# A change to a kernel

A Trainium2 kernel in raw Bass. Each change is traced through the code before it is run; then its result is given, and at the end why.

## The inputs

From the reference program:

~~~python
D_MODEL = 2048
BATCH = 1
SEQ = 512
DEPTH = 1
CHUNK = 64
HEAD_DIM = 128
SWA_Q_HEADS = 8
SWA_KV_HEADS = 2
SWA_GROUP = SWA_Q_HEADS // SWA_KV_HEADS
WINDOW = 128
WINDOW_CHUNKS = WINDOW // CHUNK
FOX_HEADS = 8
Q_BLOCK = 128
ROPE_THETA = 10000.0
D_FF = ((8 * D_MODEL // 3 + 255) // 256) * 256
EPS = 1e-6
NEG_INF = -1e30
SWA_Q_W = SWA_Q_HEADS * HEAD_DIM
SWA_KV_W = SWA_KV_HEADS * HEAD_DIM
FOX_W = FOX_HEADS * HEAD_DIM
IN_WIDTHS = (SWA_Q_W, SWA_KV_W, SWA_KV_W, FOX_W, FOX_W, FOX_W, FOX_HEADS, D_MODEL, D_MODEL)
IN_TOTAL = sum(IN_WIDTHS)
kernel_name = 'hybrid_swa_sink_fox_swiglu_adaln_block'
_drawn_inputs = setup_inputs
def setup_inputs(seed: int = 0) -> dict:
    key = jax.random.key(seed)
    ks = jax.random.split(key, 20)
    L, D = DEPTH, D_MODEL
    def nrm(k, shape, scale):
        return jax.random.normal(k, shape, jnp.float32) * scale
    return {
        'x': nrm(ks[0], (BATCH, SEQ, D), 1.0),
        'c': nrm(ks[1], (BATCH, D), 1.0),
        'w_ada': nrm(ks[2], (L, D, 6 * D), 0.5 * D ** -0.5),
        'b_ada': nrm(ks[3], (L, 6 * D), 0.01),
        'norm1_w': 1.0 + nrm(ks[4], (L, D), 0.02),
        'w_in': nrm(ks[5], (L, D, IN_TOTAL), D ** -0.5),
        'b_forget': 1.0 + nrm(ks[6], (L, FOX_HEADS), 0.5),
        'swa_q_norm_w': 1.0 + nrm(ks[7], (L, HEAD_DIM), 0.02),
        'swa_k_norm_w': 1.0 + nrm(ks[8], (L, HEAD_DIM), 0.02),
        'swa_sinks': nrm(ks[9], (L, SWA_Q_HEADS), 0.5),
        'fox_q_norm_w': 1.0 + nrm(ks[10], (L, HEAD_DIM), 0.02),
        'fox_k_norm_w': 1.0 + nrm(ks[11], (L, HEAD_DIM), 0.02),
        'w_o_swa': nrm(ks[12], (L, SWA_Q_W, D), SWA_Q_W ** -0.5),
        'w_o_fox': nrm(ks[13], (L, FOX_W, D), FOX_W ** -0.5),
        'w_out': nrm(ks[14], (L, D, D), D ** -0.5),
        'norm2_w': 1.0 + nrm(ks[15], (L, D), 0.02),
        'w_ffn_in': nrm(ks[16], (L, D, 2 * D_FF), D ** -0.5),
        'w_ffn_out': nrm(ks[17], (L, D_FF, D), D_FF ** -0.5),
    }
def setup_inputs(seed=0):
    import zlib
    import numpy as np
    out = dict(_drawn_inputs(seed))
    spreads = {}
    factors = {'b_ada': 5.848,
     'norm1_w': 8.0,
     'swa_q_norm_w': 8.0,
     'swa_k_norm_w': 8.0,
     'swa_sinks': 8.0,
     'fox_q_norm_w': 8.0,
     'fox_k_norm_w': 8.0,
     'norm2_w': 8.0}
    for name, (base, spread) in spreads.items():
        noise = np.random.default_rng([zlib.crc32(name.encode()), seed]).standard_normal(out[name].shape)
        drawn = base * np.exp(spread * noise) if base else spread * noise
        out[name] = __import__('jax').numpy.asarray(drawn.astype(out[name].dtype))
    for name, factor in factors.items():
        out[name] = (out[name] * factor).astype(out[name].dtype)
    return out
~~~

## The kernel

This version passes the check below. Parts that the changes do not touch are left out, as marked.

~~~python
from contextlib import ExitStack
import numpy as np
import concourse.bass as bass
from concourse import mybir
P = 128
ALU = mybir.AluOpType
ACT = mybir.ActivationFunctionType
F32 = mybir.dt.float32
F32R = mybir.dt.float32r
D = 2048
S = 512
TB = S // P
KD = D // P
DH = 128
# ... lines 15 to 31 left out
UK = 4
UN = 2 * P
RING = 4
LEAD = 3
GK = 2
G_N = KD // GK
RG = (4, 4, 4, 2, 2)
RG0 = (0, 4, 8, 12, 14)
R_SLOTS = 3
# ... lines 41 to 45 left out
C_R, C_N, C_I = B_R + B_N * (B_I - 1) + B_LAST, 4, D // UN
D_R, D_N, D_I = C_R + C_N * C_I, 8, D // UN // 2
E_R = D_R + D_N * D_I
STEP = KD // UK
# ... lines 50 to 54 left out
C_U = B_U + B_N * (B_I - 1) + B_LAST
D_U = C_U + 2 * C_N * C_I
HB = 2 * P
BLOCKS = 7
# ... lines 59 to 65 stand in the diff
    table = []
    for s in range(PAIRS):
        for g in range(PG):
            table.append((0, g, s, PAIRS))
    for g in range(PG, FG):
        for s in range(PAIRS):
            table.append((1, g, s, PAIRS))
# ... lines 73 to 80 stand in the diff
LAST_C = len(CHUNKS) - 1
Q_BASE = [sum(7 * g[3] for g in GROUPS[:i]) for i in range(NG)]
S_BASE = [sum(g[3] for g in GROUPS[:i]) for i in range(NG)]
STEPS = [(i, idx, d) for i in range(NG) for idx in range(7) for d in range(GROUPS[i][3])]
RING2 = 3
def step_no(i, idx, d):
    return Q_BASE[i] + idx * GROUPS[i][3] + d
def done_no(i, idx):
    return step_no(i, idx, GROUPS[i][3] - 1) + 1
ROWS0 = P + 3 * S + 2 * P
CONST_W = ROWS0 + 2 * S + HQ
def shape_constants():
    half = DH // 2
# ... lines 94 to 108 left out
def build_block(nc, x, c, w_ada, b_ada, norm1_w, w_in, b_forget, swa_q_norm_w, swa_k_norm_w,
                swa_sinks, fox_q_norm_w, fox_k_norm_w, w_o_swa, w_o_fox, w_out, norm2_w,
                w_ffn_in, w_ffn_out, consts, out):
    with ExitStack() as ctx:
        def sem(name):
            return ctx.enter_context(nc.semaphore(name))
        T = 4 * S
        arena_base = (nc.sbuf_base + 31) // 32 * 32
        arena_bytes = nc.sbuf_usable_end - arena_base
        def at(name, offset, cols, dt=F32):
            assert offset + 4 * cols <= arena_bytes, (name, offset, cols)
            return nc.alloc_sbuf_tensor_at(name, [P, cols], dt, offset=arena_base + offset)
        H = 0
        STORE = H + 2 * KD * T
        RAW = STORE + 36 * T
        WHI = RAW + RING * 4 * UK * UN
        WLO = WHI + RING * 4 * UK * UN
        SMALL = WLO + RING * 4 * UK * UN
        ONES = SMALL + 2400
        FORGET = ONES + 4 * P
# ... lines 129 to 157 left out
        mov = at("mov", H, PAIRS * 2 * CW, F32R)
        blocks_of = [at("blocks0", STORE + 24 * T, 8 * HB), at("blocks1", STORE + 28 * T, 8 * HB)]
        ht = at("ht", STORE + 32 * T, 2 * S)
        q12 = [at("q12_0", STORE + 34 * T, 2 * HB, F32R), at("q12_1", FORGET + 9 * T, 2 * HB, F32R)]
        u_stage = at("u_stage", STORE + 28 * T, 2 * CW, F32R)
        w_sum = [at("w_sum0", WHI + 14 * T, 4 * HB), at("w_sum1", FORGET + 7 * T, 4 * HB)]
# ... lines 164 to 179 stand in the diff
        small_all = at("small_all", SMALL, (ONES - SMALL) // 4)
        small, o = {}, 0
        for name, cols in (("ident", P), ("ones", P), ("mod", 6 * KD), ("bada", 6 * KD), ("vec", 52),
# ... lines 183 to 189 left out
        ident, ones, mod, bada, vec = (small[n] for n in ("ident", "ones", "mod", "bada", "vec"))
# ... lines 191 to 230 left out
        bank = [ctx.enter_context(nc.psum_tensor(f"bank{b}", [P, S], F32)) for b in range(8)]
        x_fm = nc.dram_tensor("x_fm", [KD, P, S], F32).ap()
        gate_fm = nc.dram_tensor("gate_fm", [2 * KD, P, S], F32).ap()
        y_fm = nc.dram_tensor("y_fm", [KD, P, S], F32).ap()
        u_fm = nc.dram_tensor("u_fm", [FG, BLOCKS, P, S], F32).ap()
        y_tm = nc.dram_tensor("y_tm", [TB, P, D], F32).ap()
        g2_row = nc.dram_tensor("g2_row", [1, D], F32).ap()
        raw_landed = [sem(f"raw_landed{s}") for s in range(RING)]
# ... lines 239 to 242 left out
        x_landed = [sem(f"x_landed{t}") for t in range(TB)]
        ones_set, vecs_turned, vecs_copied, cact_done = (
            sem("ones_set"), sem("vecs_turned"), sem("vecs_copied"), sem("cact_done"))
        chunk_landed = [sem(f"chunk_landed{j}") for j in range(R_SLOTS)]
        weights_ready = sem("weights_ready")
        g_landed = [sem("g_landed0"), sem("g_landed1")]
        x_squared, r_root, r_ready, diag_ready = (
            sem("x_squared"), sem("r_root"), sem("r_ready"), sem("diag_ready"))
        x_turned, xt_copied, xt_dve, x_spilled, xn_ready, xn_copied = (
            sem("x_turned"), sem("xt_copied"), sem("xt_dve"), sem("x_spilled"), sem("xn_ready"), sem("xn_copied"))
# ... lines 253 to 273 left out
        xr_landed = [sem("xr_landed0"), sem("xr_landed1")]
# ... lines 275 to 277 left out
        e_raw = [sem(f"e_raw{n}") for n in range(RING)]
        sums_done, hi_p, hi_s, lo_p, lo_s = sem("sums_done"), sem("hi_p"), sem("hi_s"), sem("lo_p"), sem("lo_s")
        e_unit, prod_done = sem("e_unit"), sem("prod_done")
        h2_blocks, h2_comb, h2_hi, q_ready = sem("h2_blocks"), sem("h2_comb"), sem("h2_hi"), sem("q_ready")
        ev_act, ev_dve = sem("ev_act"), sem("ev_dve")
        t_ready, h2_hi_t = sem("t_ready"), sem("h2_hi_t")
        sg_done, u_mul, u_comb, u_hi_done, u_ready, u_stored = (
# ... lines 285 to 291 stand in the diff
        w_oa_k = w_o_swa[0].rearrange("(t p) n -> p t n", p=P)
        w_of_k = w_o_fox[0].rearrange("(t p) n -> p t n", p=P)
# ... lines 294 to 297 left out
        out_tb = out[0].rearrange("(t p) n -> t p n", p=P)
        def tile(t, n, width=S):
            if isinstance(n, int):
                return t[:, n * width:(n + 1) * width]
            return t[:, bass.ds(n * width, width)]
# ... lines 303 to 310 left out
        after = {id(a): b for a, b in zip((ph_a, ph_b, ph_c), (ph_b, ph_c, ph_d))}
# ... lines 312 to 351 left out
        def chunk(c):
            w = RG[c // STEP] * P
            slot = c % R_SLOTS * RING * UK * UN
# ... lines 355 to 381 left out
        FIRST_SLOT = {1: 0, 2: 1, 4: 0, 5: 1, 6: 0, 7: 1}
        FIRST_AFTER = {3: 0, 4: 1, 5: 2, 6: 4, 7: 5}
# ... lines 384 to 405 stand in the diff
            if what == "t":
                return sums_done, n + d + 1
            if what == "r":
                return sums_done, n + steps + (d + 1 if d < steps - 1 else steps)
            if what == "q":
                return sums_done, n + 2 * steps + d + 1
            return sums_done, n + 3 * steps + d + 1
        def evicted(i, idx):
            first = sum(1 for g in GROUPS if g[0] == 0)
            if i < first and idx < 3:
                return ev_act, 2 * (FG - PG) + 2 * (3 * i + idx + 1)
# ... lines 417 to 431 stand in the diff
        swa_blocks = [list(range(max(qb - 1, 0), qb + 1)) for qb in range(TB)]
        def starts(blocks):
# ... lines 434 to 444 left out
        def _(sp):
            sp.dma_start(ident[:], consts[:, 0:P]).then_inc(const_landed, 16)
# ... lines 447 to 462 left out
            def load_first(p):
                k0 = p * GK
# ... lines 465 to 504 left out
            def load_gates(i, n):
                for j in range(n):
                    split(B_R + B_N * i + j - RING)
                    c0 = G0 + (j // 4) * D + i * UN
# ... lines 509 to 530 left out
            for v, (part, g, s, steps) in enumerate(UNITS):
                if v >= RING:
                    sp.wait_ge(lo_p, v - RING + 1)
                    if v - RING >= V0:
                        sp.wait_ge(sums_done, 3 * (v - RING - V0 + 1))
                dst = e_raw_slot(v).rearrange("p (k n) -> p k n", k=2)
                for half, c0 in enumerate((DFF + g * HB, g * HB)):
                    sp.dma_start(dst[:, :, half * HB:(half + 1) * HB],
                                 w_fi_k[:, 2 * s:2 * s + 2, c0:c0 + HB]).then_inc(e_raw[v % RING], 16)
            def load_w(i, d, k, n, dst, got):
# ... lines 541 to 591 stand in the diff
                if ks[0] == 0:
                    pe.wait_ge(lo_done, r + 1)
                whi, wlo = unit(w_hi, slot), unit(w_lo, slot)
                for k in ks:
                    if ready is not None:
                        pe.wait_ge(ready, reads(k0 + k))
                    for t, b in enumerate(banks):
# ... lines 599 to 603 left out
                        mm = nc.tensor.matmul(bank[b][:], lhsT=wlo[:, cols], rhs=xh, start=False, stop=last_k)
                if ks[-1] == UK - 1:
                    mm.then_inc(unit_done, 1)
            def cols_of_step(s):
                pe.wait_ge(ada_summed, s + 3)
                pe.wait_ge(col_copied, s + 1)
                for t in range(2):
                    mm = nc.tensor.matmul(bank[4][:, t:t + 1], lhsT=ada_sum[:, t * P:(t + 1) * P],
# ... lines 612 to 839 left out
            def plain_unit(v, g, s):
# ... lines 841 to 843 left out
                for k in range(2):
                    for part in range(2):
                        for t in range(2):
# ... lines 847 to 858 left out
                            else:
# ... lines 860 to 864 left out
                                mm = nc.tensor.matmul(b[:], lhsT=wl, rhs=later[0], start=False, stop=last,
# ... lines 866 to 869 left out
            for v, (part, g, s, steps) in enumerate(UNITS):
# ... lines 871 to 879 left out
                pe.wait_ge(lo_s, v - V0 + 1)
                for idx, (bk, wb, qb) in enumerate(products):
# ... lines 882 to 884 left out
                    for t in range(2):
# ... lines 886 to 892 left out
                        mm = nc.tensor.matmul(dst, lhsT=wl, rhs=xh, start=False, stop=last, skip_group_check=True)
                    if last and idx < BLOCKS - 1:
# ... lines 895 to 902 stand in the diff
                        pe.wait_ge(ev_act, 2 * e + 1 + idx)
# ... lines 904 to 943 stand in the diff
                    x = piece(2 * d + s, u_piece)
# ... lines 945 to 951 stand in the diff
                        mm = nc.tensor.matmul(dst, lhsT=xl, rhs=tile(wh, s), start=False, stop=last, skip_group_check=True)
                mm.then_inc(e_unit, 1)
        @block.scalar
        def _(act):
            def split(ph, i, j, last):
                at_ = ahead(ph, i, j, last)
                if at_ is None:
                    return
                r, slot, use = numbers(*at_)
                act.wait_ge(raw_landed[slot], use * 32 + 32)
                act.wait_ge(unit_done, r - RING + 1)
                ws = numbers(at_[0], 0, at_[2])[0] % RING
                view = [unit(t, s) for t, s in ((w_raw, slot), (w_hi, ws))]
                nc.scalar.activation(view[1], view[0], ACT.Copy).then_inc(hi_done, 1)
# ... lines 966 to 1260 left out
            def evict(g):
# ... lines 1262 to 1265 left out
                nc.scalar.activation(blk(b0, 0, 2), bank[4][:], ACT.Copy).then_inc(ev_act, 1)
# ... lines 1267 to 1270 left out
            def u_high(g):
                act.wait_ge(u_comb, 3 * g + 3)
                if g == 0:
                    act.wait_ge(t_ready, PAIRS)
                else:
                    act.wait_ge(u_stored, 16 * g)
                nc.scalar.activation(u_stage[:].rearrange("p (b h n) -> p b h n", b=BLOCKS, h=2)[:, :, 0, :],
                                     blk(b0, 1, 7).rearrange("p (b n) -> p b n", b=BLOCKS), ACT.Copy).then_inc(u_hi_done, 1)
            def high_2(q):
# ... lines 1280 to 1287 stand in the diff
                    act.wait_ge(e_unit, NV + q - RING2 + 1)
                elif q == 1:
                    act.wait_ge(lo_s, NV - V0)
                else:
                    act.wait_ge(e_unit, NV - 2 if q == 0 else NV - 1)
                nc.scalar.activation(hi_ring[q % RING2][:], source[:], ACT.Copy).then_inc(hi_p, 1)
# ... lines 1294 to 1316 stand in the diff
            for s in range(PAIRS):
                high_p(2 * s + 2)
                if s + 1 < PAIRS:
# ... lines 1320 to 1348 left out
            for q, (i, idx, d) in enumerate(STEPS):
                if q >= RING2:
                    high_2(q)
                if q == RING2:
                    silu(FG - 1)
                if q == RING2 + 3:
# ... lines 1355 to 1362 stand in the diff
            def split(ph, i, j, last):
                at_ = ahead(ph, i, j, last)
                if at_ is None:
                    return
                r, slot, use = numbers(*at_)
# ... lines 1368 to 1370 left out
                v.tensor_tensor(lo, raw, hi.bitcast(F32), ALU.subtract).then_inc(lo_done, 1)
# ... lines 1372 to 1716 left out
            def evict(g, w):
# ... lines 1718 to 1731 left out
                v.tensor_tensor(c21, bank[3][:], c21, ALU.add).then_inc(ev_dve, 1)
                dve.wait_ge(e_unit, w + 1)
                dve.wait_ge(ev_dve, 7 * (g - PG) + 4)
                v.tensor_tensor(c12, bank[2][:], c12, ALU.subtract).then_inc(ev_dve, 1)
            def u_product(g):
                dve.wait_ge(ev_dve, 7 * (g - PG) + 6)
                for t in range(2):
                    dve.wait_ge(sg_done, 2 * g + t + 1)
                    dst = blk(b0, 2 - 2 * t, 2)
                    v.tensor_tensor(dst, blk(b0, 4 + 2 * t, 2), dst, ALU.mult).then_inc(u_mul, 1)
            def u_low(g):
                dve.wait_ge(u_hi_done, g + 1)
                stage = u_stage[:].rearrange("p (b h n) -> p b h n", b=BLOCKS, h=2)
                v.tensor_tensor(stage[:, :, 1, :], blk(b0, 1, 7).rearrange("p (b n) -> p b n", b=BLOCKS),
# ... lines 1746 to 1752 stand in the diff
            def form_t(i, d):
                dve.wait_ge(lo_p, NV + step_no(i, 0, d) + 1)
                dve.wait_ge(*y_landed_2(i, d))
# ... lines 1756 to 1801 stand in the diff
            low_p(1)
            h2_low(0)
            for s in range(PAIRS - 1):
# ... lines 1805 to 1831 left out
            for w in range(V0, NV):
# ... lines 1833 to 1860 left out
                g = ends(w - 4)
                if g is not None and 0 < g < FG:
# ... lines 1863 to 1874 stand in the diff
                if idx == 0 and d and q >= RING2:
                    form_t(i, d - 1)
# ... lines 1877 to 1885 left out
                if q == RING2 + 3:
                    u_low(FG - 1)
                if idx == 2:
# ... lines 1889 to 1900 stand in the diff
            g = nc.gpsimd
            pool.sem_inc(ada_summed, 2 + ADA0_STEPS)
# ... lines 1903 to 1912 left out
            def add_halves(s, accs, s_set):
                pool.wait_ge(ada_mac, s * (STEP * UK) + STEP * UK)
# ... lines 1915 to 1931 left out
            c0 = P + 2 * S
# ... lines 1933 to 1971 left out
            def residuals(i, last):
                for q in range(2):
                    pool.wait_ge(x2_done, 4 * i + 2 * q + 2)
                    pool.dma_start(xr[:, 2 * q * S:(2 * q + 2) * S].rearrange("p (k s) -> p k s", k=2),
                                   x_fm[bass.ds(4 * i + 2 * q, 2)].rearrange("k p s -> p k s")
                                   ).then_inc(xr_landed[q], 16)
                for q in range(2):
# ... lines 1979 to 1983 left out
                    pool.dma_start(y_fm[bass.ds(2 * d, 2)].rearrange("k p s -> p k s"),
                                   x2[:, bass.ds(2 * d * S, 2 * S)].rearrange("p (k s) -> p k s", k=2)
                                   ).then_inc(y_spilled, 16)
# ... lines 1987 to 2005 stand in the diff
                               u_stage[:].bitcast(F32).rearrange("p (b n) -> p b n", b=BLOCKS)).then_inc(u_stored, 16)
# ... lines 2007 to 2079 stand in the diff
def kernel(**inputs):
    import concourse.bacc as bacc
# ... lines 2082 to 2095 left out
~~~

## The check

Each version is built for the chip and then run in the instruction-level simulator with its race detector on. The run must end, and the outputs must be finite and agree with the reference within bounds. A version can fail by a data race, a semaphore race, a deadlock, NaN or inf, wrong values, a read of memory that it has not written, or a refusal by the build. The simulator fills memory that was never written with NaN and refuses most reads of bytes that still belong to an earlier tile.

## Change 1, to the kernel above

~~~diff
--- before.py
+++ after.py
@@ -59,7 +59,7 @@
 CW = BLOCKS * HB
 PAIRS = KD // 2
 FG = DFF // HB
-CHUNKS = (8, 8, 6)
+CHUNKS = (6, 8, 8)
 PG = 2
 V0 = PG * PAIRS
 def ffn_units():
@@ -73,8 +73,11 @@
     return table
 UNITS = ffn_units()
 NV = len(UNITS)
-assert sum(CHUNKS) == FG and CHUNKS[0] == PAIRS and all(n % 2 == 0 for n in CHUNKS)
-PRODUCTS = ((1, "b11", "a"), (3, "t", "c"), (5, "r", "a"), (2, "b21", "b"), (4, "q", "a"), (6, "b22", "c"), (0, "n", "a"))
+assert sum(CHUNKS) == FG and max(CHUNKS) == PAIRS and all(n % 2 == 0 for n in CHUNKS)
+PRODUCTS = ((1, "b11", "a"), (3, "t", "c"), (5, "r", "a"), (6, "b22", "c"), (4, "q", "a"), (2, "b21", "b"), (0, "n", "a"))
+Y11, Y22, Y12, Y21 = range(4)
+ADDED = {0: Y11, 1: Y22, 2: Y12, 3: Y12, 4: Y22, 5: Y11, 6: Y21}
+LAST_OF = {Y12: 3, Y22: 4, Y11: 5, Y21: 6}
 OG = D // (2 * S)
 GROUPS = [(c, n, sum(CHUNKS[:c]), CHUNKS[c] // 2) for c in range(len(CHUNKS)) for n in range(OG)]
 NG = len(GROUPS)
@@ -164,16 +167,14 @@
         w_slot = [at("w_slot0", WHI, 2 * CW, F32R), at("w_slot1", WHI + 7 * T, 2 * CW, F32R),
                   at("w_slot2", FORGET, 2 * CW, F32R)]
         xw = [at(f"xw{d}", RAW + 2 * d * T, 2 * S) for d in range(4)]
-        yw = [at(f"yw{d}", FORGET + (4 + 2 * d) * T if d < 3 else WHI, 2 * S) for d in range(4)]
-        zw = [at(f"zw{d}", (WHI + 2 * T, WHI + 4 * T, STORE + 24 * T, STORE + 26 * T)[d], 2 * S) for d in range(4)]
-        ww = [at(f"ww{d}", STORE + (32 + 2 * d) * T, 2 * S) for d in range(2)]
+        yw = [at(f"yw{d}", FORGET + (4 + 2 * d) * T if d < 3 else STORE + 24 * T, 2 * S) for d in range(4)]
+        zw = [at(f"zw{d}", WHI + 2 * d * T if d < 3 else STORE + 26 * T, 2 * S) for d in range(4)]
         hi_ring = [at(f"hi_ring{d}", (WHI + 8 * T, WHI + 12 * T, FORGET)[d], 2 * S, F32R) for d in range(RING2)]
         lo_ring = [at(f"lo_ring{d}", (WHI + 10 * T, WHI + 14 * T, FORGET + 2 * T)[d], 2 * S, F32R) for d in range(RING2)]
         y_t = [at(f"y_t{d}", (WHI + 6 * T, STORE + 28 * T, STORE + 30 * T)[d], 2 * S) for d in range(3)]
-        g2b = at("g2b", H + 42 * T, D)
-        x2t = [at(f"x2t{d}", H + (46 + 2 * d) * T, 2 * S) for d in range(4)]
-        scaled = at("scaled", H + 54 * T, 2 * S)
-        x2f = [at("x2f0", RAW + 6 * T, 2 * S), at("x2f1", WHI, 2 * S)]
+        x2f = at("x2f", STORE + 32 * T, 2 * S)
+        g2b = [at(f"g2b{d}", STORE + (34 + d) * T, S) for d in range(2)]
+        scaled = yw[0]
         xr = at("xr", STORE + 24 * T, 4 * S)
         sq2 = at("sq2", STORE + 28 * T, 2 * S)
         sumsq = at("sumsq", STORE + 30 * T, S)
@@ -285,7 +286,7 @@
             sem("sg_done"), sem("u_mul"), sem("u_comb"), sem("u_hi_done"), sem("u_ready"), sem("u_stored"))
         mov_landed = [sem(f"mov_landed{n}") for n in range(PAIRS)]
         y_landed = [sem(f"y_landed{n}") for n in range(3)]
-        mov_rest, y_stored, g2_moved = sem("mov_rest"), [sem(f"y_stored{n}") for n in range(3)], sem("g2_moved")
+        y_stored, g2_out, g2_got = [sem(f"y_stored{n}") for n in range(3)], sem("g2_out"), sem("g2_got")
         gate_mul, gated, last_steps, out_stored = sem("gate_mul"), sem("gated"), sem("last_steps"), sem("out_stored")
         w_in_k = w_in[0].rearrange("(t p) n -> p t n", p=P)
         w_ada_k = w_ada[0].rearrange("(t p) n -> p t n", p=P)
@@ -384,22 +385,22 @@
         NORM_BANKS = (0, 1, 2, 3, 5, 6, 7)
         COLS_AMONG = {3: 1, 7: 2, 10: 3, 13: 4}
         FILL = (18, 4, 7, 0, 0)
-        TOKENS = (TB // 2, 0, TB // 2, 0)
-        Y_COLS = (0, 1, 1, 0)
+        TOKENS = {Y11: TB // 2, Y22: 0, Y12: TB // 2, Y21: 0}
+        Y_COLS = {Y11: 0, Y22: 1, Y12: 1, Y21: 0}
         PAIR_A, PAIR_B, PAIR_C = ((7, 0), (3, 2)), (5, 1), (6, 4)
         def pair(i, name):
             return {"a": PAIR_A[i % 2], "b": PAIR_B, "c": PAIR_C}[name]
         def piece(s, q):
             return mov[:, s * 2 * CW + q * 2 * HB:s * 2 * CW + (q + 1) * 2 * HB]
         def x_landed_2(i, d):
-            return e_raw[d], 32 * NV // RING + 16 * (i + 1)
+            before = sum(1 for g in GROUPS[:i] if g[3] > d)
+            return e_raw[d], 32 * NV // RING + 16 * (before + 1)
         def y_landed_2(i, d):
-            return raw_landed[d], 32 * ((D_U + 2 * D_N * D_I) // RING) + 16 * (i + 1)
-        def z_landed_2(i, d):
-            return x_landed[d], 16 * (i + 2)
-        def w_landed_2(i, d):
-            m = S_BASE[i] + d
-            return g_landed[m % 2], 32 * (G_N // 2) + 16 * (m // 2 + 1)
+            before = sum(1 for g in GROUPS[:i] if g[3] > d)
+            return raw_landed[d], 32 * ((D_U + 2 * D_N * D_I) // RING) + 16 * (before + 1)
+        def z_landed_2(i, d, half):
+            before = sum(1 for g in GROUPS[:i] if g[3] > d)
+            return x_landed[d], 16 * (2 * before + half + 2)
         def formed(i, what, d):
             n = 3 * (NV - V0) + 4 * S_BASE[i]
             steps = GROUPS[i][3]
@@ -417,15 +418,33 @@
             if i < first:
                 return ev_dve, 7 * (FG - PG) + 2 * (4 * i + idx - 2)
             return ev_dve, 7 * (FG - PG) + 2 * (4 * first + 7 * (i - first) + idx + 1)
-        def y_place(r, dram):
-            i, e = divmod(r, 4)
+        def y_place(i, e, dram):
             n0 = (GROUPS[i][1] * 2 + Y_COLS[e]) * S
             return dram[TOKENS[e]:TOKENS[e] + 2, :, n0:n0 + S].rearrange("t p n -> p t n")
-        def landed_no(r):
-            return 16 * (r // 3 - (3, 3, 2)[r % 3] + 1)
-        def gated_no(r):
-            m = r - 4 * (NG - OG)
-            return m + 1 if m < 4 * OG - 2 else {4 * OG - 1: 4 * OG - 1, 4 * OG - 2: 4 * OG}[m]
+        def y_slot(i, e):
+            if e in (Y12, Y21):
+                return 2, 2 * i + (e == Y21)
+            return (i + (e == Y22)) % 2, i
+        def y_at(i, e):
+            return y_t[y_slot(i, e)[0]]
+        def y_free(i, e):
+            slot, use = y_slot(i, e)
+            return y_stored[slot], 16 * use
+        def y_got(i, e):
+            slot, use = y_slot(i, e)
+            return y_landed[slot], 16 * (use - (2 * OG if slot == 2 else OG) + 1)
+        def gated_no(i, e):
+            return 4 * (i - NG + OG) + (Y12, Y22, Y11, Y21).index(e) + 1
+        def turns(i, idx, d):
+            if i == NG - 1 and (idx, d) == (6, GROUPS[i][3] - 1):
+                return [(i, Y21)]
+            if d:
+                return []
+            if i == NG - 1 and idx == 0:
+                return [(i - 1, Y21)]
+            return [(i, e) for e, at_ in ((Y12, 3), (Y22, 4), (Y11, 6)) if idx == at_]
+        def residual_got(i, e):
+            return chunk_landed[0], 32 * len(range(0, STEP * len(RG), R_SLOTS)) + 16 * gated_no(i, e)
         def two(t):
             return t[:].rearrange("p (t n) -> p t n", t=2)
         fox_blocks = [list(range(qb + 1)) for qb in range(TB)]
@@ -541,51 +560,47 @@
                 c, g, p0, steps = GROUPS[i]
                 t0, c0 = 2 * (p0 + 2 * d) + k, (2 * g + n) * S
                 sp.dma_start(two(dst), w_fo_k[:, t0:t0 + 3:2, c0:c0 + S]).then_inc(got, 16)
-            def load_b21(i, d):
-                m = S_BASE[i] + d
-                if m >= 2:
-                    before = (i, d - 2) if d >= 2 else (i - 1, GROUPS[i - 1][3] - 2 + d)
-                    sp.wait_ge(*formed(before[0], "n", before[1]))
-                elif m == 0:
-                    sp.wait_ge(u_stored, 16 * FG)
-                load_w(i, d, 1, 0, ww[m % 2], g_landed[m % 2])
-            for d in range(4):
+            def load_b21(i):
+                for d in range(GROUPS[i][3]):
+                    sp.wait_ge(lo_p, NV + step_no(i, 3, d) + 1)
+                    load_w(i, d, 1, 0, zw[d], x_landed[d])
+            for d in range(GROUPS[0][3]):
                 sp.wait_ge(lo_p, NV - RING + d + 1)
                 sp.wait_ge(sums_done, 3 * (NV - RING + d - V0 + 1))
                 load_w(0, d, 0, 0, xw[d], e_raw[d])
-            for d in range(4):
-                if d in (0, 3):
-                    sp.wait_ge(e_unit, NV - 1 if d == 0 else NV)
+            sp.wait_ge(e_unit, NV - 1)
+            for d in range(GROUPS[0][3]):
                 load_w(0, d, 0, 1, yw[d], raw_landed[d])
-            for d in range(4):
-                if d == 2:
+            sp.wait_ge(e_unit, NV)
+            for d in range(GROUPS[0][3]):
+                load_w(0, d, 1, 1, zw[d], x_landed[d])
+            load_b21(0)
+            for i in range(1, NG):
+                new = range(GROUPS[i - 1][3], GROUPS[i][3])
+                if new:
                     sp.wait_ge(u_ready, FG)
-                load_w(0, d, 1, 1, zw[d], x_landed[d])
-            load_b21(0, 0)
-            load_b21(0, 1)
-            for i in range(NG):
-                for d in range(2, GROUPS[i][3]):
-                    load_b21(i, d)
-                if i + 1 == NG:
-                    break
-                for d in range(GROUPS[i + 1][3]):
-                    sp.wait_ge(lo_p, NV + step_no(i, 4, d) + 1)
-                    load_w(i + 1, d, 0, 1, yw[d], raw_landed[d])
-                for d in range(GROUPS[i + 1][3]):
-                    sp.wait_ge(lo_p, NV + step_no(i, 5, d) + 1)
-                    load_w(i + 1, d, 1, 1, zw[d], x_landed[d])
-                for d in range(GROUPS[i + 1][3]):
-                    sp.wait_ge(lo_p, NV + step_no(i, 6, d) + 1)
-                    load_w(i + 1, d, 0, 0, xw[d], e_raw[d])
-                for d in range(2):
-                    load_b21(i + 1, d)
-            c0 = (GROUPS[NG - 1][1] * 2 + Y_COLS[3]) * S
+                    sp.wait_ge(lo_p, NV)
+                    sp.wait_ge(sums_done, 3 * (NV - V0))
+                for d in range(GROUPS[i][3]):
+                    if d not in new:
+                        sp.wait_ge(lo_p, NV + step_no(i - 1, 4, d) + 1)
+                    load_w(i, d, 0, 1, yw[d], raw_landed[d])
+                for d in range(GROUPS[i][3]):
+                    if d not in new:
+                        sp.wait_ge(*formed(i - 1, "n", d))
+                    load_w(i, d, 1, 1, zw[d], x_landed[d])
+                for d in range(GROUPS[i][3]):
+                    if d not in new:
+                        sp.wait_ge(lo_p, NV + step_no(i - 1, 6, d) + 1)
+                    load_w(i, d, 0, 0, xw[d], e_raw[d])
+                load_b21(i)
+            c0 = (GROUPS[NG - 1][1] * 2 + Y_COLS[Y21]) * S
             for t in range(2):
                 sp.wait_ge(last_steps, 3 + t)
-                sp.dma_start(out_tb[TOKENS[3] + t][:, c0:c0 + S], tile(y_t[(4 * NG - 1) % 3], t)).then_inc(out_stored, 16)
+                sp.dma_start(out_tb[TOKENS[Y21] + t][:, c0:c0 + S], tile(y_at(NG - 1, Y21), t)).then_inc(out_stored, 16)
             sp.wait_ge(out_stored, 16 * 2)
-            for d in range(3):
-                sp.wait_ge(y_stored[d], 16 * len(range(d, 4 * NG - 1, 3)))
+            for slot, uses in enumerate((NG, NG, 2 * NG - 1)):
+                sp.wait_ge(y_stored[slot], 16 * uses)
         @block.tensor
         def _(pe):
             def gemm(r, slot, hi, lo, k0, banks, first, last, ready=None, reads=None, ks=range(UK)):
@@ -895,8 +910,8 @@
                         mm.then_inc(prod_done, 1)
                 mm.then_inc(e_unit, 1)
             def banks_free(i, idx):
-                if idx in (2, 4, 5, 6):
-                    pe.wait_ge(*evicted(i, {2: 0, 4: 2, 5: 1, 6: 4}[idx]))
+                if idx in (2, 3, 4, 6):
+                    pe.wait_ge(*evicted(i, {2: 0, 3: 1, 4: 2, 6: 4}[idx]))
                 elif i == 0:
                     e = FG - 1 - PG
                     if idx < 2:
@@ -904,40 +919,47 @@
                     if idx:
                         pe.wait_ge(ev_dve, 7 * e + (3 if idx == 1 else 2))
                 elif idx:
-                    pe.wait_ge(*evicted(i - 1, {1: 5, 3: 3}[idx]))
+                    pe.wait_ge(*evicted(i - 1, {1: 3, 5: 5}[idx]))
+                    if idx == 5 and GROUPS[i][0] == LAST_C:
+                        pe.wait_ge(gated, gated_no(i, Y12))
                 elif i == 1:
                     pe.wait_ge(ev_dve, 7 * (FG - PG))
                 else:
                     pe.wait_ge(*evicted(i - 2, 6))
                     if i == NG - 1:
-                        pe.wait_ge(xt_copied, 2 * TB + 4)
+                        pe.wait_ge(gated, gated_no(i - 1, Y11))
+            def spare(i, e):
+                return PAIR_B if e in (Y12, Y21) else PAIR_A[(i + 1) % 2]
             def turn_residual(i, e):
-                m = 4 * (i - NG + OG) + e
-                spare = PAIR_A[(i + 1) % 2]
-                if e == 0:
+                if e == Y12:
+                    pe.wait_ge(*evicted(i - 1, 5))
+                    if i > NG - OG:
+                        pe.wait_ge(gated, gated_no(i - 1, Y21))
+                elif e == Y22:
                     pe.wait_ge(*evicted(i - 1, 6))
+                elif e == Y11:
+                    pe.wait_ge(gated, gated_no(i, Y22))
                 else:
-                    pe.wait_ge(xt_copied, 2 * TB + m)
-                pe.wait_ge(xr_landed[m % 2], 16 * (D_I + m // 2 + 1))
+                    pe.wait_ge(*evicted(i, 5))
+                pe.wait_ge(*residual_got(i, e))
                 for t in range(2):
                     for k in range(4):
-                        mm = nc.tensor.transpose(bank[spare[t]][:, k * P:(k + 1) * P],
-                                                 x2f[m % 2][:, k * HB + t * P:k * HB + (t + 1) * P], ident[:])
+                        mm = nc.tensor.transpose(bank[spare(i, e)[t]][:, k * P:(k + 1) * P],
+                                                 x2f[:, k * HB + t * P:k * HB + (t + 1) * P], ident[:])
                 mm.then_inc(x_turned, 1)
             for q, (i, idx, d) in enumerate(STEPS):
                 c, n, p0, steps = GROUPS[i]
                 u_piece, _, name = PRODUCTS[idx]
+                if c == LAST_C:
+                    for j, e in turns(i, idx, d):
+                        turn_residual(j, e)
                 if d == 0:
                     banks_free(i, idx)
-                    if c > 0 and n == 0:
-                        pe.wait_ge(mov_landed[idx], 16 * (c + 1))
-                    if c == LAST_C and 2 <= idx < 6:
-                        turn_residual(i, idx - 2)
+                    if c > 0 and n == 0 or i == 0 and idx >= 3:
+                        pe.wait_ge(mov_landed[idx], 16 * (c + (1 if idx < 3 else 2)))
                 if i == 0 and idx == 0:
                     pe.wait_ge(mov_landed[2 * d], 16)
                     pe.wait_ge(mov_landed[2 * d + 1], 16)
-                if i == 0 and idx == 1 and d == steps - 1:
-                    pe.wait_ge(mov_rest, 32)
                 pe.wait_ge(lo_p, NV + q + 1)
                 wh, wl = hi_ring[q % RING2], lo_ring[q % RING2]
                 for s in range(2):
@@ -945,7 +967,7 @@
                     for t in range(2):
                         xh, xl = x[:, t * P:(t + 1) * P], x[:, HB + t * P:HB + (t + 1) * P]
                         dst = bank[pair(i, name)[t]][:]
-                        first = d == 0 and s == 0 and idx in (0, 1, 3)
+                        first = d == 0 and s == 0 and idx in (0, 1, 5)
                         last = d == steps - 1 and s == 1
                         nc.tensor.matmul(dst, lhsT=xh, rhs=tile(wh, s), start=first, stop=False, skip_group_check=True)
                         nc.tensor.matmul(dst, lhsT=xh, rhs=tile(wl, s), start=False, stop=False, skip_group_check=True)
@@ -1280,8 +1302,8 @@
                 i, idx, d = STEPS[q]
                 m = S_BASE[i] + d
                 source, ready = {"b11": (xw[d], x_landed_2(i, d)), "t": (xw[d], formed(i, "t", d)),
-                                 "r": (xw[d], formed(i, "r", d)), "b21": (ww[m % 2], w_landed_2(i, d)),
-                                 "q": (yw[d], formed(i, "q", d)), "b22": (zw[d], z_landed_2(i, d)),
+                                 "r": (xw[d], formed(i, "r", d)), "b21": (zw[d], z_landed_2(i, d, 1)),
+                                 "q": (yw[d], formed(i, "q", d)), "b22": (zw[d], z_landed_2(i, d, 0)),
                                  "n": (xw[d], formed(i, "n", d))}[PRODUCTS[idx][1]]
                 act.wait_ge(*ready)
                 if q >= RING2:
@@ -1294,23 +1316,24 @@
             def begin_y(i, idx):
                 if GROUPS[i][0] or idx >= 3:
                     return
-                r = 4 * i + (0, 1, 2)[idx]
                 act.wait_ge(e_unit, NV + done_no(i, idx))
-                if r >= 3:
-                    act.wait_ge(y_stored[r % 3], 16 * (r // 3))
-                elif r:
+                if i:
+                    act.wait_ge(*y_free(i, ADDED[idx]))
+                elif idx:
                     act.wait_ge(u_stored, 16 * FG)
                 for t in range(2):
-                    nc.scalar.activation(tile(y_t[r % 3], t), bank[pair(i, PRODUCTS[idx][2])[t]][:], ACT.Copy
+                    nc.scalar.activation(tile(y_at(i, ADDED[idx]), t), bank[pair(i, PRODUCTS[idx][2])[t]][:], ACT.Copy
                                          ).then_inc(ev_act, 1)
-            def copy_residual(i, e):
-                m = 4 * (i - NG + OG) + e
-                act.wait_ge(x_turned, 4 * TB + m + 1)
-                if m >= 4:
-                    act.wait_ge(gated, m - 3)
-                for t in range(2):
-                    op = nc.scalar.activation(tile(x2t[m % 4], t), bank[PAIR_A[(i + 1) % 2][t]][:], ACT.Copy)
-                op.then_inc(xt_copied, 1)
+            def load_residual(i, e):
+                n = gated_no(i, e)
+                if n == 1:
+                    act.wait_ge(u_stored, 16 * FG)
+                else:
+                    act.wait_ge(x_turned, 4 * TB + n - 1)
+                k0 = (GROUPS[i][1] * 2 + Y_COLS[e]) * 4
+                act.dma_start(x2f[:].rearrange("p (k n) -> p k n", k=4),
+                              y_fm[k0:k0 + 4, :, TOKENS[e] * P:TOKENS[e] * P + HB].rearrange("k p n -> p k n")
+                              ).then_inc(residual_got(i, e)[0], 16)
             high_p(1)
             h2_block(0)
             h2_high(0)
@@ -1355,8 +1378,13 @@
                     u_high(FG - 1)
                 if d == 2 and (idx or i):
                     begin_y(*((i, idx - 1) if idx else (i - 1, 6)))
-                if GROUPS[i][0] == LAST_C and d == 0 and idx >= 3:
-                    copy_residual(i, idx - 3)
+                if i == NG - OG and idx == 0 and d == 0:
+                    load_residual(i, Y12)
+                if GROUPS[i][0] == LAST_C and d == GROUPS[i][3] - 1:
+                    for j, e in turns(i, idx, 0):
+                        n = gated_no(j, e)
+                        if n < 4 * OG:
+                            load_residual(NG - OG + n // 4, (Y12, Y22, Y11, Y21)[n % 4])
         @block.vector
         def _(dve):
             v = nc.vector
@@ -1746,7 +1774,7 @@
                                 stage[:, :, 0, :].bitcast(F32), ALU.subtract).then_inc(u_ready, 1)
             def low_2(q):
                 i, idx, d = STEPS[q]
-                source = {"b21": ww[(S_BASE[i] + d) % 2], "q": yw[d], "b22": zw[d]}.get(PRODUCTS[idx][1], xw[d])
+                source = {"b21": zw[d], "q": yw[d], "b22": zw[d]}.get(PRODUCTS[idx][1], xw[d])
                 dve.wait_ge(hi_p, NV + q + 1)
                 v.tensor_tensor(lo_ring[q % RING2][:], source[:], hi_ring[q % RING2][:].bitcast(F32), ALU.subtract
                                 ).then_inc(lo_p, 1)
@@ -1756,46 +1784,58 @@
                 v.tensor_tensor(xw[d][:], yw[d][:], xw[d][:], ALU.subtract).then_inc(sums_done, 1)
             def form_r(i, d):
                 dve.wait_ge(lo_p, NV + step_no(i, 1, d) + 1)
-                dve.wait_ge(*z_landed_2(i, d))
+                dve.wait_ge(*z_landed_2(i, d, 0))
                 v.tensor_tensor(xw[d][:], zw[d][:], xw[d][:], ALU.add).then_inc(sums_done, 1)
             def form_q(i, d):
                 dve.wait_ge(*formed(i, "t", d))
                 v.tensor_tensor(yw[d][:], zw[d][:], yw[d][:], ALU.add).then_inc(sums_done, 1)
             def form_n(i, d):
-                dve.wait_ge(lo_p, NV + step_no(i, 3, d) + 1)
-                v.tensor_tensor(xw[d][:], ww[(S_BASE[i] + d) % 2][:], xw[d][:], ALU.subtract).then_inc(sums_done, 1)
+                dve.wait_ge(lo_p, NV + step_no(i, 5, d) + 1)
+                v.tensor_tensor(xw[d][:], zw[d][:], xw[d][:], ALU.subtract).then_inc(sums_done, 1)
             def add_y(i, idx):
-                e = {0: 0, 1: 1, 2: 2, 3: 0, 4: 1, 5: 2, 6: 3}[idx]
-                r, c = 4 * i + e, GROUPS[i][0]
+                e, c = ADDED[idx], GROUPS[i][0]
                 if c == 0 and idx < 3:
                     return
                 dve.wait_ge(e_unit, NV + done_no(i, idx))
-                if c == 0 and idx < 6:
-                    dve.wait_ge(*evicted(i, e))
-                elif c == 0:
-                    if r >= 3:
-                        dve.wait_ge(y_stored[r % 3], 16 * (r // 3))
-                elif idx in (0, 1, 2, 6):
-                    dve.wait_ge(y_landed[r % 3], landed_no(r))
+                if idx in (3, 4, 5):
+                    dve.wait_ge(*evicted(i, {3: 2, 4: 1, 5: 0}[idx]))
+                elif c:
+                    dve.wait_ge(*y_got(i, e))
                 else:
-                    dve.wait_ge(*evicted(i, e))
+                    dve.wait_ge(*y_free(i, e))
                 for t in range(2):
-                    y, src = tile(y_t[r % 3], t), bank[pair(i, PRODUCTS[idx][2])[t]][:]
+                    y, src = tile(y_at(i, e), t), bank[pair(i, PRODUCTS[idx][2])[t]][:]
                     if c == 0 and idx == 6:
                         v.tensor_copy(y, src).then_inc(ev_dve, 1)
                     else:
                         v.tensor_tensor(y, src, y, ALU.add).then_inc(ev_dve, 1)
+            def gate_2(i, e):
+                if (i, e) == (NG - 1, Y21):
+                    dve.wait_ge(*y_got(i, e))
+                else:
+                    dve.wait_ge(*evicted(i, LAST_OF[e]))
+                dve.wait_ge(g2_got, 16 * (2 * (i - NG + OG) + Y_COLS[e] + 1))
+                v.tensor_tensor(two(y_at(i, e)), two(y_at(i, e)), g2b[Y_COLS[e]][:, None, :].to_broadcast([P, 2, S]),
+                                ALU.mult).then_inc(gate_mul, 1)
+            def add_residual(i, e):
+                dve.wait_ge(gate_mul, gated_no(i, e))
+                dve.wait_ge(x_turned, 4 * TB + gated_no(i, e))
+                for t in range(2):
+                    b = (PAIR_B if e in (Y12, Y21) else PAIR_A[(i + 1) % 2])[t]
+                    op = v.tensor_tensor(tile(y_at(i, e), t), bank[b][:], tile(y_at(i, e), t), ALU.add)
+                op.then_inc(gated, 1)
             def add_last():
                 i = NG - 1
-                g2 = g2b[:, (GROUPS[i][1] * 2 + Y_COLS[3]) * S:(GROUPS[i][1] * 2 + Y_COLS[3] + 1) * S]
+                add_residual(i, Y11)
+                gate_2(i, Y21)
+                add_residual(i, Y21)
                 dve.wait_ge(e_unit, NV + done_no(i, 6))
-                dve.wait_ge(g2_moved, 32)
                 for t in range(2):
-                    v.tensor_tensor(tile(scaled, t), bank[pair(i, "a")[t]][:], g2, ALU.mult).then_inc(last_steps, 1)
-                dve.wait_ge(gated, gated_no(4 * NG - 1))
+                    v.tensor_tensor(tile(scaled, t), bank[pair(i, "a")[t]][:], g2b[0][:], ALU.mult).then_inc(last_steps, 1)
+                dve.wait_ge(gated, gated_no(i, Y21))
                 for t in range(2):
                     dve.wait_ge(last_steps, t + 1)
-                    y = tile(y_t[(4 * NG - 1) % 3], t)
+                    y = tile(y_at(i, Y21), t)
                     v.tensor_tensor(y, tile(scaled, t), y, ALU.add).then_inc(last_steps, 1)
             h2_scale(0, 0)
             h2_scale(0, 1)
@@ -1863,12 +1903,13 @@
                     u_low(g)
             for q, (i, idx, d) in enumerate(STEPS):
                 last_d = GROUPS[i][3] - 1
+                if q == RING2:
+                    form_t(0, 0)
                 if q >= RING2:
                     low_2(q)
                 if q == RING2:
+                    form_t(0, 1)
                     u_product(FG - 1)
-                    form_t(0, 0)
-                    form_t(0, 1)
                 if q == RING2 + 1:
                     dve.wait_ge(u_mul, 2 * FG)
                     comb_first(b0, u_comb, 3 * (FG - 1))
@@ -1889,12 +1930,18 @@
                     if d == 0:
                         form_r(i, last_d)
                     form_q(i, d)
-                if idx == 3 and d:
+                if idx == 5 and d:
                     form_n(i, d - 1)
-                if idx == 4 and d == 0:
+                if idx == 6 and d == 0:
                     form_n(i, last_d)
-                if d == 2 and (idx or i):
-                    add_y(*((i, idx - 1) if idx else (i - 1, 6)))
+                j, before = (i, idx - 1) if idx else (i - 1, 6)
+                if d == 2 and j >= 0:
+                    add_y(j, before)
+                if j >= 0 and GROUPS[j][0] == LAST_C and before >= 3 and d == last_d:
+                    gate_2(j, ADDED[before])
+                j, before = (i, idx - 2) if idx >= 2 else (i - 1, idx + 5)
+                if j >= 0 and GROUPS[j][0] == LAST_C and before >= 3 and d == 0:
+                    add_residual(j, ADDED[before])
             add_last()
         @block.gpsimd
         def _(pool):
@@ -1987,19 +2034,16 @@
             each(pool, D_I, residuals)
             pool.wait_ge(mod_ready, 3 * KD + 1)
             pool.dma_start(g2_row.rearrange("a (k p) -> p (a k)", p=P), mod[:, 5 * KD:6 * KD],
-                           allow_slow_non_contiguous=True).then_inc(g2_moved, 16)
+                           allow_slow_non_contiguous=True).then_inc(g2_out, 16)
             def load_first_mov(s):
                 pool.wait_ge(e_unit, NV - PAIRS + s + 1)
                 dst = mov[:, s * 2 * CW:(s + 1) * 2 * CW].bitcast(F32).rearrange("p (b n) -> p b n", b=BLOCKS)
                 src = u_fm[s].rearrange("b p n -> p b n")
-                if s < PAIRS - 1:
-                    pool.dma_start(dst, src).then_inc(mov_landed[s], 16)
-                else:
-                    b = PRODUCTS[0][0]
-                    pool.dma_start(dst[:, b:b + 1], src[:, b:b + 1]).then_inc(mov_landed[s], 16)
-                    for k in range(b):
-                        pool.dma_start(dst[:, k:k + 1], src[:, k:k + 1]).then_inc(mov_rest, 16)
-                    pool.dma_start(dst[:, b + 1:BLOCKS], src[:, b + 1:BLOCKS]).then_inc(mov_rest, 16)
+                pool.dma_start(dst[:, 1:6:2], src[:, 1:6:2]).then_inc(mov_landed[s], 16)
+            def load_mov(c, idx):
+                size, p0, b = CHUNKS[c], sum(CHUNKS[:c]), PRODUCTS[idx][0]
+                dst = mov[:, 0:size * 2 * CW].bitcast(F32).rearrange("p (s b n) -> p s b n", s=size, b=BLOCKS)[:, :, b, :]
+                pool.dma_start(dst, u_fm[p0:p0 + size, b].rearrange("s p n -> p s n")).then_inc(mov_landed[idx], 16)
             def store_u(k):
                 pool.wait_ge(u_ready, k + 1)
                 pool.dma_start(u_fm[k].rearrange("b p n -> p b n"),
@@ -2007,73 +2051,45 @@
             for k in range(FG - 2):
                 store_u(k)
             pool.wait_ge(u_stored, 16 * CHUNKS[0])
-            for s in range(PAIRS):
+            for s in range(CHUNKS[0]):
                 load_first_mov(s)
                 if s == 3:
                     store_u(FG - 2)
+            pool.wait_ge(e_unit, NV + done_no(0, 0))
+            load_mov(0, 3)
+            load_mov(0, 4)
             store_u(FG - 1)
-            def load_y(r):
-                if r >= 4 * NG:
+            load_mov(0, 5)
+            load_mov(0, 6)
+            def load_y(i, e):
+                if i >= NG:
                     return
-                pool.wait_ge(y_stored[r % 3], 16 * (r // 3))
-                if GROUPS[r // 4][0]:
-                    pool.dma_start(two(y_t[r % 3]), y_place(r, y_tm)).then_inc(y_landed[r % 3], 16)
-            def load_mov(c, idx):
-                size, p0, b = CHUNKS[c], sum(CHUNKS[:c]), PRODUCTS[idx][0]
-                pool.wait_ge(e_unit, NV + done_no(OG * c - 1, idx))
-                dst = mov[:, 0:size * 2 * CW].bitcast(F32).rearrange("p (s b n) -> p s b n", s=size, b=BLOCKS)[:, :, b, :]
-                pool.dma_start(dst, u_fm[p0:p0 + size, b].rearrange("s p n -> p s n")).then_inc(mov_landed[idx], 16)
-            def load_residual(m):
-                if m >= 4 * OG:
-                    return
-                r = 4 * (NG - OG) + m
-                i, e = divmod(r, 4)
-                if m >= 2:
-                    pool.wait_ge(x_turned, 4 * TB + m - 1)
-                k0 = (GROUPS[i][1] * 2 + Y_COLS[e]) * 4
-                pool.dma_start(x2f[m % 2][:].rearrange("p (k n) -> p k n", k=4),
-                               y_fm[k0:k0 + 4, :, TOKENS[e] * P:TOKENS[e] * P + HB].rearrange("k p n -> p k n")
-                               ).then_inc(xr_landed[m % 2], 16)
-            def scale_add(r):
-                i, e = divmod(r, 4)
-                m, last = r - 4 * (NG - OG), r == 4 * NG - 1
-                n0 = (GROUPS[i][1] * 2 + Y_COLS[e]) * S
-                if last:
-                    pool.wait_ge(y_landed[r % 3], landed_no(r))
-                else:
-                    pool.wait_ge(*evicted(i, 3 + e))
-                pool.wait_ge(g2_moved, 32)
-                y = two(y_t[r % 3])
-                nc.gpsimd.tensor_tensor(y, y, g2b[:, n0:n0 + S][:, None, :].to_broadcast([P, 2, S]), ALU.mult
-                                        ).then_inc(gate_mul, 1)
-                pool.wait_ge(xt_copied, 2 * TB + m + 1)
-                pool.wait_ge(gate_mul, gated_no(r))
-                nc.gpsimd.tensor_tensor(y, y, two(x2t[m % 4]), ALU.add).then_inc(gated, 1)
+                pool.wait_ge(*y_free(i, e))
+                if GROUPS[i][0]:
+                    pool.dma_start(two(y_at(i, e)), y_place(i, e, y_tm)).then_inc(y_got(i, e)[0], 16)
+            def load_g2(i, half):
+                n0 = (GROUPS[i][1] * 2 + half) * S
+                pool.dma_start(g2b[half][:], g2_row[:, n0:n0 + S].to_broadcast([P, S])).then_inc(g2_got, 16)
+            pool.wait_ge(g2_out, 16)
+            for half in range(2):
+                load_g2(NG - OG, half)
             for i, (c, n, p0, steps) in enumerate(GROUPS):
-                if c == LAST_C and n == 0:
-                    pool.wait_ge(g2_moved, 16)
-                    pool.wait_ge(lo_p, NV + step_no(i - 1, 6, 3) + 1)
-                    pool.dma_start(g2b[:], g2_row.to_broadcast([P, D])).then_inc(g2_moved, 16)
-                    load_residual(0)
-                    load_residual(1)
                 for idx in range(7):
                     if n == OG - 1 and c < LAST_C:
+                        pool.wait_ge(e_unit, NV + done_no(i, idx))
                         load_mov(c + 1, idx)
-                    if c == LAST_C and 2 <= idx <= 5:
-                        load_residual(4 * (i - NG + OG) + idx)
-                    r = 4 * i + idx - 3
-                    if idx < 3 or r == 4 * NG - 1:
+                    e = ADDED[idx]
+                    if idx < 3 or (i, e) == (NG - 1, Y21):
                         continue
                     if c < LAST_C:
                         pool.wait_ge(*evicted(i, idx))
-                        pool.dma_start(y_place(r, y_tm), two(y_t[r % 3])).then_inc(y_stored[r % 3], 16)
+                        pool.dma_start(y_place(i, e, y_tm), two(y_at(i, e))).then_inc(y_free(i, e)[0], 16)
                     else:
-                        if r == 4 * NG - 2:
-                            scale_add(4 * NG - 1)
-                        scale_add(r)
-                        pool.wait_ge(gated, gated_no(r))
-                        pool.dma_start(y_place(r, out_tb), two(y_t[r % 3])).then_inc(y_stored[r % 3], 16)
-                    load_y(r + 3)
+                        pool.wait_ge(gated, gated_no(i, e))
+                        pool.dma_start(y_place(i, e, out_tb), two(y_at(i, e))).then_inc(y_free(i, e)[0], 16)
+                    load_y(*{Y12: (i, Y21), Y22: (i + 1, Y11), Y11: (i + 1, Y22), Y21: (i + 1, Y12)}[e])
+                    if c == LAST_C and n + 1 < OG and e in (Y22, Y21):
+                        load_g2(i + 1, Y_COLS[e])
 _INS = ["x", "c", "w_ada", "b_ada", "norm1_w", "w_in", "b_forget", "swa_q_norm_w", "swa_k_norm_w",
         "swa_sinks", "fox_q_norm_w", "fox_k_norm_w", "w_o_swa", "w_o_fox", "w_out", "norm2_w",
         "w_ffn_in", "w_ffn_out"]
~~~

### Trace

1. Hunks in order.
   - CHUNKS goes (8,8,6) to (6,8,8).
   - PRODUCTS swaps b21 and b22 (idx 5 and 3). ADDED and LAST_OF are new.
   - yw, zw, x2f, g2b and `scaled` move; ww and x2t go.
   - Semaphores g2_out and g2_got are added; mov_rest and g2_moved go.
   - x/y/z landing counts, y slots, `gated_no`, `turns` and `residual_got` are new.
   - SP loads b21 into zw.
   - PE: `banks_free`, residual transposes, and the `mov_landed` waits change.
   - ACT issues the residual DMA.
   - DVE does the gate and residual add.
   - Pool: `load_first_mov` loads blocks 1, 3, 5; `load_mov(0, 3..6)` brings the rest; y traffic is rearranged.

2. Constants. DFF = 5632, so FG = 22. PAIRS = 8, NV = 16 + 160 = 176, V0 = 16. OG = 2. GROUPS = (0,0,0,3), (0,1,0,3), (1,0,6,4), (1,1,6,4), (2,0,14,4), (2,1,14,4), and NG = 6. The assertion holds: the sum is 22, the maximum is 8, and all are even.

3. Memory, with T = 2048 bytes. mov takes 56T from H, ending at STORE+24T.
   - yw[3] is STORE+24..26 and zw[3] is STORE+26..28.
   - y_t[1] and y_t[2] are STORE+28..32, x2f is STORE+32..34, g2b is STORE+34..36, and RAW starts at STORE+36T.
   - zw[0..2] take WHI+0..6, y_t[0] WHI+6..8, and the rings WHI+8..16 and FORGET+0..4. yw[0..2] take FORGET+4..10.

   Nothing in this list overlaps. mov is 8 pairs wide again in the last chunk, which is why g2b had to leave H+42T.

4. Are the first writes to these bytes safe? zw[0] now starts at WHI, inside w_slot0. Its load follows `sp.wait_ge(e_unit, NV)`, so every unit's product is finished. yw[0..2] keep their old places behind `NV - 1`. yw[3] and zw[3] lie on blocks0, and their first load (i = 2, new = range(3, 4)) follows `sp.wait_ge(u_ready, FG)`. xw[3] follows lo_p 176 and sums_done 480. These are ordered.

5. Does b21 overwrite b22 while form_q still needs it? `load_b21` waits `lo_p, NV + step_no(i, 3, d) + 1`. On DVE, form_r(d) and form_q(d) are issued by the idx 2 pass, before low_2 of (i,3,d). VectorE is strict FIFO, and low_2 of that step waits on hi_p besides. form_n comes from idx 5 on and waits lo_p of step (i,5,d), whose source is b21. The zw counts on x_landed[d] are 16 for the early load, then 32 for b22 and 48 for b21. That agrees with `16 * (2 * before + half + 2)`.

6. form_t in group 0. With 3 steps, q = 3 is (0,1,0), whose source is t of d = 0. `form_t(0, 0)` now stands before `low_2(3)`. ACT's high_2(3) waits sums_done n+1, which that instruction supplies. form_t(0,2) should come from the left-out lines after the idx 0 test; not judged.

7. PSUM banks. A holds idx 0, 2, 4, 6; C holds idx 1, 3; B holds idx 5.
   - `{2: 0, 3: 1, 4: 2, 6: 4}` waits for the previous eviction of the same pair each time.
   - `first` at idx 0, 1, 5 opens each pair.
   - For later groups, `{1: 3, 5: 5}` names the last product of the group before in C and B; in the last chunk, where B also takes residual transposes, idx 5 waits for `gated_no(i, Y12)` as well.

   The sums are unchanged: Y11 = idx 0 + idx 5, Y22 = idx 1 + idx 4, Y12 = idx 2 + idx 3, Y21 = idx 6.

8. Moving operand of chunk 0: who loads which block, and on which semaphore? `for s in range(CHUNKS[0]): load_first_mov(s)` runs s = 0..5. Each issues `dst[:, 1:6:2]` with `.then_inc(mov_landed[s], 16)`. So mov_landed[0..5] reach 16, while mov_landed[6] and [7] stay 0. Blocks 1, 3, 5 are what idx 0, 1, 2 read. Step 0 of PE waits mov_landed[2d] and [2d+1] for d = 0, 1, 2, i.e. 0..5: met.

9. Then Pool waits `e_unit, NV + done_no(0, 0)` = 179 and issues load_mov(0,3), (0,4), store_u(21), load_mov(0,5), (0,6). Each load_mov adds 16 to mov_landed[idx]. Values afterwards: mov_landed[3] = 32, [4] = 32, [5] = 32, and [6] = 16.

10. Does Pool get that far? 179 needs only the three idx 0 steps. store_u(21) needs u_ready 22, from DVE at q = 6, which needs ACT's u_high at q = 6 with u_stored 336. store_u(20) was issued at s = 3, so no circle forms there. ACT's wait for u_stored 352 comes at (0,2,2), q = 8, after u_high.

11. PE's waits: `if c > 0 and n == 0 or i == 0 and idx >= 3: pe.wait_ge(mov_landed[idx], 16 * (c + (1 if idx < 3 else 2)))`. For i = 0:
   - idx 3 wants 32 and has 32.
   - idx 4 wants 32 and has 32.
   - idx 5 wants 32 and has 32.
   - idx 6 wants 16 * (0 + 2) = 32 and has 16.

   The formula counts one first-load increment for every idx of 3 or more, yet s = 6 is never loaded in a chunk of 6 pairs.

12. Can anything else lift mov_landed[6] to 32? The next increment is load_mov(1, 6). Pool issues it only in the loop at i = 1 (n == OG - 1), after `pool.wait_ge(e_unit, NV + done_no(1, 6))`. e_unit gets there only once PE has finished group 1, and PE is stopped at (0, 6, 0). Pool's printed lines hold no other increment. Before the change s ran 0..7 and mov_landed[6] had 16 from chunk 0, with the chunk 1 wait being exactly 32; a further hidden increment would have let that wait pass before the load landed. So PE waits on Pool and Pool on PE.

13. Remaining places, all after this point.
   - y slots: Y12 and Y21 in slot 2 with uses 2i and 2i+1; Y11 and Y22 alternate in slots 0 and 1. The store totals NG, NG, 2NG-1 fit.
   - y_got for i = 2 gives 16 for slots 0 and 1, and slot 2 use 4 gives 16.
   - The chunk_landed[0] base of 32 * 7 rests on left-out lines.
   - The new DVE operands (PSUM bank, SBUF tile) have only one PSUM input, which is legal.

14. Weighing. Memory placement, bank order and operand order in group 0 close. The mov_landed[6] threshold is unreachable on every schedule, and it is met at the first group's last product, before any residual or gating code runs. The forecast is that the run stops there: PE waits for 32 on a semaphore stuck at 16, and SP, ACT, DVE and Pool then queue up behind it.

Verdict before the run: it deadlocks (chance of passing: 3 in 100).

### Result

The version deadlocked.

~~~text
DeadlockException: Deadlock detected!
simulate(): machine quiescent with 8 timeline(s) still parked — deadlock:
  Core 0: PL waits for DVE, DVE waits for ACT, ACT waits for PE, PE waits for PL.
  The program has branches, so an instruction said to be still to come may never run.
  Core 0: PL is stuck at I-26084 (DMACopy, kernel.py:2086): ev_dve (Sem220) is 146 and must be >= 148. DVE I-24989 (TensorCopy, kernel.py:1809) would add 1, but comes 8 instructions after I-24976, where DVE is stuck; 63 more instructions would add to it.
  Core 0: DVE is stuck at I-24976 (TensorTensor, kernel.py:1779): hi_p (Sem209) is 197 and must be >= 198. ACT I-20097 (Activation, kernel.py:1315) would add 1, but ACT is stuck at it; 132 more instructions would add to it.
  Core 0: ACT is stuck at I-20097 (Activation, kernel.py:1315): e_unit (Sem213) is 194 and must be >= 195. PE I-15947 (Matmult, kernel.py:974) would add 1, but comes 12 instructions after I-15935, where PE is stuck; 135 more instructions would add to it.
  Core 0: PE is stuck at I-15935 (EventSemaphore, just before kernel.py:972): mov_landed6 (Sem235) is 16 and must be >= 32. PL I-26110 (DMACopy, kernel.py:2046) would add 16, but comes 14 instructions after I-26084, where PL is stuck; 1 more instruction would add to it.
  Core 0: SP is stuck at I-1483 (DMACopy, kernel.py:562): lo_p (Sem211) is 197 and must be >= 207. DVE I-24976 (TensorTensor, kernel.py:1779) would add 1, but DVE is stuck at it; 132 more instructions would add to it.
~~~

## Trying a fix

Steps 11 and 12 found it: PE's `mov_landed6` is 16, must be >= 32, and Pool's next increment lies behind its `ev_dve` wait (146 of 148). The count must include the first load only for `idx < CHUNKS[0]`; index 6 in chunks 1 and 2 needs the same correction.

~~~diff
--- before.py
+++ after.py
@@ -957,5 +957,5 @@
                     banks_free(i, idx)
                     if c > 0 and n == 0 or i == 0 and idx >= 3:
-                        pe.wait_ge(mov_landed[idx], 16 * (c + (1 if idx < 3 else 2)))
+                        pe.wait_ge(mov_landed[idx], 16 * (c + (idx < CHUNKS[0]) + (idx >= 3)))
                 if i == 0 and idx == 0:
                     pe.wait_ge(mov_landed[2 * d], 16)
~~~

Index 6 now waits for 16, 32 and 48 in chunks 0, 1 and 2, the sums of its loads; indices 0 to 5 keep their counts. Each wait still needs its own load to land. Groups 1 to 5, with four-step chunks, residual transposes and gating, were hidden by the deadlock; their printed counts close, but the `chunk_landed[0]` and `x_turned` bases rest on left-out lines, and `g2b[0]` overlaps the end of `u_stage`. A pass is likelier than not. Chance of passing: 77 in 100.

The patched version passed the check.

The run confirms that the deadlock is gone and that groups 1 to 5 end within bounds; it was not run on a chip. The patch cures the fault and gives up nothing. The forecast's "Groups 1 to 5, with four-step chunks" is wrong for group 1, which has three steps. Pool prints no `u_stored` wait between `store_u(FG - 1)` and the `load_g2` into the shared bytes; no race was reported. Within one ring a later packet's write comes after an earlier packet's read, but nothing is ordered across engines, so by the printed lines this pair rests on how the two transfers are spread.

## Why change 1 failed

A wait must be reachable by the increments that can arrive before the waiting engine itself moves on. This comes from the code and the message. The Trainium skill's page on debugging hangs names unsatisfiable semaphore waits as a cause of hangs, so a chip would hang too (not run). Before the change `load_first_mov` ran for all eight pairs, so every index had its first-load increment and `16 * (c + 1)` fitted all seven.

The trace in hindsight. The forecast was right, by the true cause; steps 8, 9, 11 and 12 decided it. Step 12's "no other increment" passes over `load_mov(2, 6)`, the "1 more instruction" of the message, which comes later still. Step 13's "all after this point" does not hold for the y slots: Pool had already stored Y12, Y22 and Y11 of group 0. Step 14's remark that the stop comes "before any residual or gating code runs" is too wide: Pool's two `load_g2` transfers stand before its group loop and were already issued. The message shows Pool held earlier than the `load_mov(1, 6)` of step 12, at the group 0 eviction wait, which tightens the same circle.

The failing run also settles step 10's question, since `store_u(FG - 1)` and group 0's products up to index 5 do complete, and step 6's `form_t(0,2)`, since the steps fed by it were passed. Step 3's list of places leaves out `u_stage`, whose last 2048 bytes `g2b[0]` shares; only order in time separates them. The failing run reached none of `turn_residual`, `gate_2` and `add_residual`. The patched version runs them and passes, which also bears out the `chunk_landed[0]` base that step 13 left to left-out lines.

To carry over. When a change alters the loads that increment a set of per-index semaphores, or the waits on them, add up the increments that can arrive before each wait, one semaphore at a time, and compare. Where first loads were cut, look above all at the indices at or beyond the new count.
